# A change to a kernel

A Trainium2 kernel in Tile for eight cores. Each change is traced through the code before it is run; then its result is given, and at the end why.

## The inputs

From the reference program:

~~~python
D_MODEL = 1024
BATCH = 1
SEQ = 1024
DEPTH = 1
GLA_HEADS = 4
GLA_V = D_MODEL // 2
GLA_DV = GLA_V // GLA_HEADS
GLA_DK = GLA_DV // 2
GLA_QK = GLA_HEADS * GLA_DK
GLA_GATE_RANK = 16
GLA_GATE_NORMALIZER = 16.0
HGRN_HEADS = 4
HGRN_V = D_MODEL - GLA_V
HGRN_DV = HGRN_V // HGRN_HEADS
HGRN_DK = 128
HGRN_K = HGRN_HEADS * HGRN_DK
MIX_WIDTH = GLA_V + HGRN_V
CHUNK = 64
D_FF = 4 * D_MODEL
N_MOD = 6
EPS = 1e-6
IN_SPLITS = (GLA_QK, GLA_QK, GLA_V, GLA_GATE_RANK, GLA_V,
             HGRN_K, HGRN_K, HGRN_V, HGRN_V)
IN_WIDTH = sum(IN_SPLITS)
IN_OFFSETS = [int(o) for o in np.cumsum(IN_SPLITS)[:-1]]
kernel_name = "hymba_style_gla_hgrn2_adaln_layer"
_drawn_inputs = setup_float32
def setup_float32(seed: int = 0) -> dict:
    key = jax.random.key(0)
    ks = jax.random.split(key, 14)
    nrm = jax.random.normal
    f32 = jnp.float32
    return {
        "x": nrm(ks[0], (BATCH, SEQ, D_MODEL), f32),
        "c": nrm(ks[1], (BATCH, D_MODEL), f32),
        "w_ada": nrm(ks[2], (DEPTH, D_MODEL, N_MOD * D_MODEL), f32) * (D_MODEL ** -0.5),
        "b_ada": nrm(ks[3], (DEPTH, N_MOD * D_MODEL), f32) * 0.02,
        "w_in": nrm(ks[4], (DEPTH, D_MODEL, IN_WIDTH), f32) * (D_MODEL ** -0.5),
        "gla_gate_w2": nrm(ks[5], (DEPTH, GLA_GATE_RANK, GLA_QK), f32) * (GLA_GATE_RANK ** -0.5),
        "gla_gate_b2": nrm(ks[6], (DEPTH, GLA_QK), f32) * 0.02,
        "gla_norm_g": 1.0 + 0.02 * nrm(ks[7], (DEPTH, GLA_DV), f32),
        "hgrn_lb_logits": nrm(ks[8], (DEPTH + 1, HGRN_K), f32) * 0.1,
        "hgrn_norm_g": 1.0 + 0.02 * nrm(ks[9], (DEPTH, HGRN_DV), f32),
        "w_out": nrm(ks[10], (DEPTH, MIX_WIDTH, D_MODEL), f32) * (MIX_WIDTH ** -0.5),
        "w_mlp1": nrm(ks[11], (DEPTH, D_MODEL, D_FF), f32) * (D_MODEL ** -0.5),
        "w_mlp2": nrm(ks[12], (DEPTH, D_FF, D_MODEL), f32) * (D_FF ** -0.5),
        "final_norm_g": 1.0 + 0.02 * nrm(ks[13], (D_MODEL,), f32),
    }
def setup_float32(seed=0):
    import zlib
    import numpy as np
    out = dict(_drawn_inputs(seed))
    spreads = {}
    factors = {'gla_gate_b2': 8.0,
     'gla_norm_g': 8.0,
     'hgrn_lb_logits': 8.0,
     'hgrn_norm_g': 8.0,
     'final_norm_g': 2.838}
    for name, (base, spread) in spreads.items():
        noise = np.random.default_rng([zlib.crc32(name.encode()), seed]).standard_normal(out[name].shape)
        drawn = base * np.exp(spread * noise) if base else spread * noise
        out[name] = __import__('jax').numpy.asarray(drawn.astype(out[name].dtype))
    for name, factor in factors.items():
        out[name] = (out[name] * factor).astype(out[name].dtype)
    return out
def setup_inputs():
    return {k: jnp.asarray(v).astype(jnp.bfloat16) for k, v in setup_float32(0).items()}
~~~

## The kernel

This version passes the check below. Parts that the changes do not touch are left out, as marked.

~~~python
import ml_dtypes
import numpy as np
import concourse.bass as bass
import concourse.tile as tile
from concourse import mybir
from concourse.expressions import smax, smin
from concourse.libnrt import get_dma_mask_from_physical, logical_to_physical_core_id
from concourse.replica_groups import PhysicalAddress
from contextlib import ExitStack
F32 = mybir.dt.float32
BF16 = mybir.dt.bfloat16
ACT = mybir.ActivationFunctionType
ALU = mybir.AluOpType
AX = mybir.AxisListType
ENG = mybir.EngineType
ALL = ("core_a", "core_b", "hbm")
GROUPS = [list(range(8))]
EPS = 1e-6
def input_shard_spec():
    return {
        "c": (None, ALL),
        "w_ada": (None, ALL, None),
    }
def _core_table():
    tab = np.zeros((8, 128, 8), np.float32)
    for r in range(8):
        h = float(r >= 4)
        g = 1.0 - h
        tab[r, :, 0] = h
        tab[r, :, 1] = g
        tab[r, :, 3] = -h
        tab[r, :, 4] = np.log(1.0 if h else 0.25)
        tab[r, :, 6] = 1.0 if h else 1.0 / 16.0
        tab[r, :, 7] = -tab[r, :, 6]
    return tab
def kernel(tc, ins, outs):
# ... lines 37 to 52 left out
    odd = pid % 2
    def at(v, hi):
        return nc.s_assert_within(v, 0, hi)
    with ExitStack() as st:
        per = st.enter_context(tc.tile_pool(name="per", bufs=1))
        psA = st.enter_context(tc.tile_pool(name="psA", bufs=1, space=bass.MemoryType.PSUM))
        early = per
        def bank(nm, tag, dt=F32):
            return psA.tile([128, 512 if dt == F32 else 1024], dt, name=nm, tag=tag)
        def ptile(sh, dt, nm, **kw):
            return per.tile(list(sh), dt, name=nm, **kw)
# ... lines 64 to 67 left out
        prx = [ptile([128, 8, 64], F32, f"prx{h}") for h in range(2)]
        xT = [[ptile([128, 8, 4, 64], BF16, f"xT{h}{b}") for b in range(2)] for h in range(2)]
        every = [ptile([128, 8, (512, 256, 256)[q]], BF16, f"every{q}") for q in range(3)]
        ones = ptile([128, 128], BF16, "ones")
# ... lines 72 to 75 left out
        ms.enter_context(tc.manual_schedule(engines={ENG.PE, ENG.Activation, ENG.DVE, ENG.SP, ENG.Pool}))
        xo = ptile([128, 1024], BF16, "xo")
        nc.sync.dma_start(out=xo[0:64, :], in_=x[0, bass.ds(at(pid * 64, 448), 64), :])
        nc.gpsimd.dma_start(out=xo[64:128, :], in_=x[0, bass.ds(at(pid * 64 + 512, 960), 64), :])
        cst = ptile([128, 192], BF16, "cst")
        nc.sync.dma_start(out=cst[:], in_=cst_d[:, :])
        ident, mask = cst[:, 0:128], cst[:, 128:192]
        c_t = ptile([128, 1], BF16, "c_t")
        nc.sync.dma_start(out=c_t[:], in_=c[0, :].rearrange("(p o) -> p o", o=1))
# ... lines 85 to 88 left out
        tab = ptile([128, 8], F32, "tab")
        nc.gpsimd.dma_start(out=tab[:], in_=core_tab[bass.ds(pid, 1), :, :].rearrange("o p f -> (o p) f"))
        w2t = ptile([128, 128], BF16, "w2t")
        lrT = ptile([128, 8, 128], BF16, "lrT")
        b2t = ptile([1, 128], BF16, "b2t")
        nc.gpsimd.memset(w2t[:], 0.0)
        nc.gpsimd.memset(b2t[:], 0.0)
        nc.gpsimd.memset(lrT[:], 0.0)
        nc.gpsimd.dma_start(out=w2t[0:16, 0:64], in_=w2g[0, :, bass.ds(at(hd * 64, 192), 64)])
        nc.gpsimd.dma_start(out=b2t[:, 0:64], in_=b2g[:, bass.ds(at(hd * 64, 192), 64)])
        bada_t = ptile([48, 128], BF16, "bada_t")
        nc.gpsimd.dma_start(out=bada_t[:], in_=b_ada[0, :].rearrange("(j p) -> j p", p=128))
        cx = ExitStack()
        cc = cx.enter_context(tc.collective(
            replica_groups=GROUPS, shared_outs=[mg0[:], mg1[:], mT[0][:], mT[1][:], *(t[:] for p in xT for t in p),
                                               *(t[:, 1] for t in h2x), *(t[:] for t in prx), *(e[:] for e in every)], sems=15))
        big = []
        def after(i, j, why):
            tc.add_manual_dep(
                i.ins, j.ins.name,
                mybir.DependencyInfo(mybir.DependencyClass.Sync, mybir.DependencyReason.DATA), reason=why)
        def load(dst, src, depth=3):
            i = nc.sync.dma_start(out=dst, in_=src)
            big.append(i)
            if len(big) > depth:
                after(i, big[-1 - depth], "limit the loads in flight")
            return i
        def wcols(off, n):
            return w_in[0, :, bass.ds(at(off, 3600 - n), n)].rearrange("(k p) f -> p k f", p=128)
        wz = ptile([128, 8, 128], BF16, "wz")
        wq = ptile([128, 8, 128], BF16, "wq")
        wv = ptile([128, 8, 128], BF16, "wv")
        wg = ptile([128, 8, 128], BF16, "wg")
        nc.sync.dma_start(out=wz[:], in_=wcols(pid * 128 + 1552, 128))
        lbl = ptile([128, 2], BF16, "lbl")
        ng = ptile([128, 2], BF16, "ng")
        for i in range(2):
            nc.sync.dma_start(
                out=lbl[:, i:i + 1],
                in_=ins["hgrn_lb_logits"][i, bass.ds(at(hd * 128, 384), 128)].rearrange("(p o) -> p o", o=1))
        nc.sync.dma_start(out=ng[:, 0:1], in_=ins["gla_norm_g"][0, :].rearrange("(p o) -> p o", o=1))
        nc.sync.dma_start(out=ng[:, 1:2], in_=ins["hgrn_norm_g"][0, :].rearrange("(p o) -> p o", o=1))
        flagH, flagG = tab[:, 0:1], tab[:, 1:2]
        epsc = ptile([128, 1], F32, "epsc")
        nc.vector.memset(epsc[:], EPS)
        nc.scalar.preload_act_table_set("natural_log_exp_and_others")
        xs = ptile([128, 2], F32, "xs")
        sj = ptile([128, 1024], BF16, "sj")
        ct = ptile([128, 1], F32, "ct")
        nc.scalar.activation(sj[:, 0:512], xo[:, 0:512], ACT.Square, accum_out=xs[:, 0:1])
        nc.vector.scalar_tensor_tensor(sj[:, 512:], xo[:, 512:], 1.0, xo[:, 512:], ALU.mult, ALU.mult, accum_out=xs[:, 1:2])
        xr = ptile([128, 1], F32, "xr")
        nc.vector.tensor_tensor(xr[:], xs[:, 0:1], xs[:, 1:2], ALU.add)
        nc.scalar.activation(ct[:], c_t[:], ACT.Exp, scale=-1.0)
        nc.scalar.activation(xr[:], xr[:], ACT.Ln, scale=1.0 / 1024, bias=epsc[:])
        nc.scalar.activation(xr[:], xr[:], ACT.Exp, scale=-0.5)
        nc.vector.tensor_scalar(ct[:], ct[:], 1.0, None, op0=ALU.add)
        nc.vector.reciprocal(ct[:], ct[:])
        cs = ptile([128, 1], BF16, "cs")
        nc.vector.tensor_tensor(cs[:], c_t[:], ct[:], ALU.mult)
        xn = ptile([128, 1024], BF16, "xn")
        nc.vector.tensor_scalar(xn[:], xo[:], xr[:], None, op0=ALU.mult)
        def dummies(n):
            wm = bank(f"wm{len(warmed)}", "p2")
            warmed.append(n)
            for i in range(n):
                nc.tensor.matmul(wm[:, 0:128], ones[:], ones[:], start=True, stop=True)
        warmed = []
        dummies(50)
        pst = bank("pst", "p0", BF16)
        ptv = pst[:].rearrange("p (k c) -> p k c", k=8)
        for k in range(8):
            nc.tensor.transpose(ptv[:, k, :], xn[:, k * 128:(k + 1) * 128], ident)
        xnT = [ptile([128, 8, 64], BF16, f"xnT{h}") for h in range(2)]
        nc.vector.tensor_copy(xnT[0][:], ptv[:, :, 0:64])
        psm = bank("psm", "p4")
        for j in range(16):
            nc.tensor.matmul(psm[:, j:j + 1], wa0[:, j * 128:(j + 1) * 128], cs[:], start=True, stop=True)
        pslr = bank("pslr", "p3", BF16)
        plv = pslr[:].rearrange("p (k c) -> p k c", k=8)
        for k in range(8):
            nc.tensor.transpose(plv[0:16, k, :], wlr[:, k, :], ident)
        nc.scalar.copy(lrT[0:16, 0:4], plv[0:16, 0:4])
        nc.scalar.copy(lrT[0:16, 4:8], plv[0:16, 4:8])
        mp0 = ptile([128, 16], F32, "mp0")
        mp_i = nc.vector.tensor_copy(mp0[:], psm[:, 0:16])
        nc.vector.tensor_scalar(w2t[:], w2t[:], flagG, None, op0=ALU.mult)
        inc = cc.remote_dma_broadcast_einops(mg0[:], mp0[:], remote_sem=cc.sems[0], repeat="R p f -> S p R f")
        cc.wait_inc(cc.sems[0], inc, acquire=[mg0[:]])
        def x_send(h):
            for b in range(2):
                inc = cc.remote_dma_broadcast_einops(
                    xT[h][b][:].rearrange("p r k c -> p r (k c)"), xnT[h][:, b * 4:b * 4 + 4, :].rearrange("p k c -> p (k c)"),
                    remote_sem=cc.sems[4 + 2 * h + b], repeat="R p f -> S p R f")
                cc.wait_inc(cc.sems[4 + 2 * h + b], inc, acquire=[xT[h][b][:]])
        x_send(0)
        psb = bank("psb", "p5", BF16)
        nc.tensor.transpose(psb[:, 0:48], bada_t[:], ident[0:48, 0:48])
        bad = ptile([128, 48], F32, "bad")
        nc.vector.tensor_copy(bad[:], psb[:, 0:48])
        identH = ptile([128, 128], BF16, "identH")
        nc.vector.tensor_scalar(identH[:], ident, flagH, None, op0=ALU.mult)
        dummies(3)
        wze = ptile([128, 8, 128], BF16, "wze")
        for hh in range(2):
            psz = bank(f"psz{hh}", f"p{6 + hh}")
            dummies(2 * hh)
            pzv = psz[:].rearrange("p (k c) -> p k c", k=4)
            for k in range(4):
                nc.tensor.matmul(pzv[:, k, :], lrT[:, hh * 4 + k, :], w2t[:], start=(k == 0), stop=False)
            nc.tensor.matmul(psz[:], identH[:], wz[:, hh * 4:hh * 4 + 4, :].rearrange("p k c -> p (k c)"), start=False, stop=True)
            nc.scalar.copy(wze[:, hh * 4:hh * 4 + 4, :], pzv)
        mod0 = ptile([128, 16], F32, "mod0")
        nc.vector.tensor_reduce(mod0[:], mg0[:].rearrange("p r j -> p j r"), axis=AX.X, op=ALU.add)
        nc.vector.tensor_tensor(mod0[:], mod0[:], bad[:, 0:16], ALU.add)
        m_i = nc.vector.tensor_scalar(mod0[:, 8:16], mod0[:, 8:16], 1.0, None, op0=ALU.add)
        xoT = ptile([128, 8, 128], BF16, "xoT")
        pso = bank("pso", "p1", BF16)
        pov = pso[:].rearrange("p (k c) -> p k c", k=8)
        for k in range(8):
            nc.tensor.transpose(pov[:, k, :], xo[:, k * 128:(k + 1) * 128], ident)
        dummies(2)
        nc.vector.tensor_scalar(b2t[:], b2t[:], tab[0:1, 1:2], None, op0=ALU.mult)
        ones1 = ptile([1, 512], BF16, "ones1")
        nc.vector.memset(ones1[:], 1.0)
        scz = []
        for h in range(2):
            z = ptile([128, 4, 128], BF16, f"scz{h}")
            nc.vector.memset(z[:], 0.0)
            scz.append(z)
        def wqcols(off):
            return wcols(pid * 64 + mx * 64 + off, 64)
        i_ld = load(wq[:, :, 0:64], wqcols(g * 1296), depth=9)
        after(i_ld, mp_i, "behind the gather")
        load(wq[:, :, 64:128], wqcols(g * 1104 + 256), depth=9)
        load(wv[:], wcols(pid * 128 + g * 1552 + 512, 128), depth=9)
        i_wg = load(wg[:], wcols(pid * 128 + g * 1536 + 1040, 128), depth=9)
        grow = ptile([128, 512], BF16, "grow")
        for b in range(2):
            nc.sync.dma_start(
                out=grow[b * 64:(b + 1) * 64, :],
                in_=ins["final_norm_g"][b * 512:(b + 1) * 512].rearrange("(o f) -> o f", o=1).to_broadcast([64, 512]))
        wa1 = []
        for i in range(2):
            t = ptile([128, 2048], BF16, f"wa1_{i}")
            load(t[:], w_ada[0, :, 2048 + i * 2048:4096 + i * 2048])
            wa1.append(t)
        wo = [ptile([128, 4, 1024], BF16, f"wo{i}", tag=f"wo{i}") for i in range(2)]
        for i in range(4):
            load(wo[i // 2][:, (i % 2) * 2:(i % 2) * 2 + 2, :], w_out[0, i * 256:(i + 1) * 256, :].rearrange("(k p) f -> p k f", p=128))
        xm = [[ptile([128, 4, 512], BF16, f"xm{h}{b}") for b in range(2)] for h in range(2)]
        def x_mod(h, b, on_pool=(), which=range(4)):
            for i in which:
                k = b * 4 + i
                d = xm[h][b][:, i, :].rearrange("p (r c) -> p r c", r=8)
                if i == 3:
                    nc.scalar.activation(d, xT[h][b][:, :, i, :], ACT.Identity, scale=mod0[:, 8 + k:9 + k], bias=mod0[:, k:k + 1])
                else:
                    eng = nc.gpsimd if i in on_pool else nc.vector
                    eng.tensor_scalar(d, xT[h][b][:, :, i, :], mod0[:, 8 + k:9 + k], mod0[:, k:k + 1], op0=ALU.mult, op1=ALU.add)
        k4 = ptile([128, 8], F32, "k4")
        lb, ck, ab, nck, gain = (k4[:, i:i + 1] for i in range(5))
        def consts():
            lf32 = ptile([128, 2], F32, "lf32")
            nc.vector.tensor_copy(lf32[:], lbl[:])
            lm = ptile([128, 1], F32, "lm")
            nc.vector.tensor_tensor(lm[:], lf32[:, 0:1], lf32[:, 1:2], ALU.max)
            nc.vector.tensor_scalar(lf32[:], lf32[:], lm[:], None, op0=ALU.subtract)
            nc.scalar.activation(lf32[:], lf32[:], ACT.Exp)
            gf = ptile([128, 2], F32, "gf")
            nc.vector.tensor_copy(gf[:], ng[:])
            nc.vector.tensor_tensor(gf[:, 0:1], gf[:, 0:1], flagG, ALU.mult)
            nc.vector.scalar_tensor_tensor(gain, gf[:, 1:2], flagH, gf[:, 0:1], ALU.mult, ALU.add)
            ls = ptile([128, 1], F32, "ls")
            nc.vector.tensor_tensor(ls[:], lf32[:, 0:1], lf32[:, 1:2], ALU.add)
            nc.vector.reciprocal(ls[:], ls[:])
            nc.vector.scalar_tensor_tensor(lb, lf32[:, 0:1], ls[:], flagH, ALU.mult, ALU.mult)
            nc.vector.scalar_tensor_tensor(ck, lf32[:, 1:2], ls[:], flagH, ALU.mult, ALU.mult)
            nc.vector.tensor_tensor(ab, lb, flagG, ALU.add)
            nc.vector.tensor_scalar(nck, ck, -1.0, None, op0=ALU.mult)
        zp, qp, gp, vp = [None] * 2, [None] * 2, [None] * 2, [None] * 2
        def proj(w, h, nm, tag, bias=None, at=None):
            ps = bank(f"ps_{nm}{h}", tag)
            for k in range(8):
                nc.tensor.matmul(ps[:], w[:, k, :], xm[h][k // 4][:, k % 4, :], start=(k == 0), stop=(k == 7 and bias is None))
                if at is not None and k in at:
                    at[k]()
            if bias is not None:
                nc.tensor.matmul(ps[:], bias[:], ones1[:], start=False, stop=True)
            return ps
        def proj_v(h, rows, tag):
            if rows[0] == 0:
                vp[h] = bank(f"vp{h}", tag)
            for r in rows:
                for k in range(8):
                    nc.tensor.matmul(vp[h][:, r * 128:(r + 1) * 128], xm[h][k // 4][:, k % 4, r * 128:(r + 1) * 128], wv[:, k, :], start=(k == 0), stop=(k == 7))
        def sb(nm, h, dt=BF16, sh=(128, 512)):
            return ptile(sh, dt, f"{nm}{h}")
        SG, W, WG, LF, CUM, EP, EM, RHO, QR, KR, KT, V, U = ([None, None] for _ in range(13))
        mids = ptile([128, 17], F32, "mids")
        def z_a(h):
            SG[h] = sb("sg", h, F32)
            W[h] = sb("w", h, F32)
            nc.scalar.activation(SG[h][:], zp[h][:], ACT.Abs)
            def exp():
                nc.scalar.activation(SG[h][:], SG[h][:], ACT.Exp, scale=-1.0)
            def ln():
                nc.scalar.activation(SG[h][:], SG[h][:], ACT.Ln, bias=1.0)
            return exp, ln
        def z_w(h):
            nc.vector.scalar_tensor_tensor(W[h][:], zp[h][:], 0.0, SG[h][:], ALU.min, ALU.subtract)
        def z_b(h):
            LF[h] = sb("lf", h, F32)
            nc.scalar.activation(SG[h][:], W[h][:], ACT.Exp)
            nc.scalar.activation(LF[h][:], SG[h][:], ACT.Ln, scale=ck, bias=ab)
        def z_wg(h):
            WG[h] = sb("wgt", h, F32)
            nc.vector.tensor_scalar(WG[h][:], W[h][:], flagG, None, op0=ALU.mult)
        def z_scan(h):
            CUM[h] = sb("cum", h, F32)
            init = 0.0 if h == 0 else CUM[0][:, 511:512]
            nc.vector.tensor_tensor_scan(CUM[h][:], LF[h][:], WG[h][:], init, ALU.add, ALU.add)
            cv = CUM[h][:].rearrange("p (n c) -> p n c", c=64)
            mid = cv[:, :, 31:32]
            nc.gpsimd.tensor_copy(mids[:, 1 + h * 8:9 + h * 8].unsqueeze(2), mid)
            RHO[h] = sb("rho", h, F32, (128, 8))
            lo = 1 - h
            nc.gpsimd.tensor_tensor(RHO[h][:, lo:8], mids[:, 1 + h * 8 + lo:9 + h * 8], mids[:, h * 8 + lo:8 + h * 8], ALU.subtract)
        def z_sub(h, lo=0, n=512):
            cv = CUM[h][:, lo:lo + n].rearrange("p (n c) -> p n c", c=64)
            nc.vector.tensor_tensor(
                LF[h][:, lo:lo + n].rearrange("p (n c) -> p n c", c=64), cv, cv[:, :, 31:32].to_broadcast([128, n // 64, 64]), ALU.subtract)
        def z_em(h, lo=0, n=512):
            if lo == 0:
                EM[h] = sb("em", h)
            nc.scalar.activation(EM[h][:, lo:lo + n], LF[h][:, lo:lo + n], ACT.Exp, scale=tab[:, 7:8])
        def z_rho(h):
            lo = 1 - h
            nc.scalar.activation(RHO[h][:, lo:8], RHO[h][:, lo:8], ACT.Exp, scale=tab[:, 6:7])
        def z_ep(h, lo=0, n=512):
            if lo == 0:
                EP[h] = sb("ep", h)
            nc.scalar.activation(EP[h][:, lo:lo + n], LF[h][:, lo:lo + n], ACT.Exp, scale=tab[:, 6:7], bias=tab[:, 4:5])
        def k_ts(h):
            KR[h] = sb("kr", h)
            nc.gpsimd.tensor_scalar(KR[h][:], SG[h][:], nck, ck, op0=ALU.mult, op1=ALU.add)
        def k_a(h, eng):
            eng.scalar_tensor_tensor(KR[h][0:64, :], qp[h][64:128, :], tab[0:64, 1:2], KR[h][0:64, :], ALU.mult, ALU.add)
        def sigm(dst, src, scale):
            t = ptile([128, 512], F32, f"sgm_{dst.tensor.name}", tag="sgm", bufs=2)
            nc.scalar.activation(t[:], src, ACT.Exp, scale=scale)
            def rest():
                nc.scalar.activation(t[:], t[:], ACT.Ln, bias=1.0)
                nc.scalar.activation(dst, t[:], ACT.Exp, scale=-1.0)
            return rest
        def q_act(h):
            QR[h] = sb("qr", h)
            return sigm(QR[h][:], qp[h][:], tab[:, 3:4])
        def q_pre(h):
            nc.vector.tensor_tensor(QR[h][:], QR[h][:], qp[h][:], ALU.mult)
        def k_fin(h, lo=0, n=512):
            nc.vector.tensor_tensor(KR[h][:, lo:lo + n], KR[h][:, lo:lo + n], EM[h][:, lo:lo + n], ALU.mult)
        def q_fin(h):
            nc.vector.tensor_tensor(QR[h][:], QR[h][:], EP[h][:], ALU.mult)
        def v_evac(h, eng):
            V[h] = sb("v", h, BF16, (128, 4, 128))
            eng(V[h][:], vp[h][:].rearrange("p (r c) -> p r c", c=128))
        def g_act(h):
            U[h] = sb("u", h)
            sigm(U[h][:], gp[h][:], -1.0)()
        def g_mul(h):
            nc.vector.tensor_tensor(U[h][:], U[h][:], gp[h][:], ALU.mult)
        ktv = [None, None]
        def kt_pe(h):
            ktp = bank(f"ktp{h}", ("p2", "p6")[h], BF16)
            ktv[h] = ktp[:, 0:512].rearrange("p (r c) -> p r c", c=128)
            for r in range(4):
                nc.tensor.transpose(ktv[h][:, r, :], KR[h][:, r * 128:(r + 1) * 128], ident)
        def kt_ev(h, eng):
            KT[h] = sb("kt", h, BF16, (128, 4, 128))
            eng(KT[h][:], ktv[h])
        scv = [None, None]
        def sc_pe(h):
            scp = bank(f"scp{h}", f"p{6 + h}")
            scv[h] = scp[:, 0:256].rearrange("p (r c) -> p r c", c=64)
            for n in range(8):
                lo = (n % 2) * 64
                nc.tensor.matmul(scv[h][lo:lo + 64, n // 2, :], KR[h][:, n * 64:n * 64 + 64], QR[h][:, n * 64:n * 64 + 64], start=True, stop=True)
        def sc_ev(h):
            for lo in (0, 64):
                nc.vector.tensor_tensor(scz[h][lo:lo + 64, :, lo:lo + 64], scv[h][lo:lo + 64], mask[lo:lo + 64].unsqueeze(1).to_broadcast([64, 4, 64]), ALU.mult)
        up = [None, None]
        def u_pe(h):
            up[h] = []
            for par in range(2):
                lo = par * 64
                ub = bank(f"up{h}{par}", (("p4", "p0"), ("p5", "p0"))[h][par])
                uv = ub[:].rearrange("p (r c) -> p r c", c=128)
                for i in range(4):
                    nc.tensor.matmul(uv[:, i, :], KT[h][lo:lo + 64, i, :], V[h][lo:lo + 64, i, :], start=True, stop=True)
                up[h].append(uv)
        op = [None, None]
        Q = [None]
        TT = [[None] * 8, [None] * 8]
        def chain(h, fill):
            for n in range(8):
                u = up[h][n % 2][:, n // 2, :]
                Qn = ptile([128, 128], F32, f"Q{h}{n}", tag="Q", bufs=6)
                if h == 0 and n == 0:
                    nc.vector.tensor_copy(Qn[:], u)
                else:
                    T = ptile([128, 128], BF16, f"T{h}{n}", tag="T", bufs=8)
                    last = h == 1 and n == 7
                    def step():
                        nc.vector.scalar_tensor_tensor(Qn[:], Q[0], RHO[h][:, n:n + 1], u, ALU.mult, ALU.add)
# ... lines 404 to 416 left out
        def intra(h):
            op[h] = bank(f"op{h}", ("p2", "p4")[h])
            for i in range(4):
                nc.tensor.matmul(op[h][:, i * 128:i * 128 + 128], V[h][:, i, :], scz[h][:, i, :], start=(i == 0), stop=False)
        def inter(h):
            for n in range(8):
                if TT[h][n] is not None:
                    nc.tensor.matmul(op[h][:, n * 64:n * 64 + 64], TT[h][n][:], QR[h][:, n * 64:n * 64 + 64], start=False, stop=(n == 7))
        SQ = [None, None]
        def norm_a(h):
            SQ[h] = sb("sq", h)
            for q in (slice(0, 256), slice(256, 512)):
                nc.scalar.activation(SQ[h][:, q], op[h][:, q], ACT.Square)
        def norm_u(h):
            nc.vector.scalar_tensor_tensor(U[h][:], op[h][:], gain, U[h][:], ALU.mult, ALU.mult)
        ssp = [None, None]
        mix = [None, None]
        def norm_pe(h):
            ssp[h] = [bank(f"ssp{h}{q}", ("p0", ("p6", "p7")[h])[q]) for q in range(2)]
            for q in range(2):
                nc.tensor.matmul(ssp[h][q][:, 0:256], ones[:], SQ[h][:, q * 256:(q + 1) * 256], start=True, stop=True)
        def norm_ln(h):
            for q in range(2):
                nc.scalar.activation(W[h][:, q * 256:(q + 1) * 256], ssp[h][q][:, 0:256], ACT.Ln, scale=1.0 / 128, bias=epsc[:])
            for q in (slice(0, 256), slice(256, 512)):
                nc.scalar.activation(SQ[h][:, q], W[h][:, q], ACT.Exp, scale=-0.5)
        def norm_b(h):
            for q in (slice(0, 256), slice(256, 512)):
                mix[h] = nc.vector.tensor_tensor(U[h][:, q], U[h][:, q], SQ[h][:, q], ALU.mult)
            inc = cc.remote_dma_broadcast_einops(
                mT[h][:], U[h][:].rearrange("p (s f) -> p s f", s=8), remote_sem=cc.sems[2 + h], rearrange="R p S f -> S p R f")
            cc.wait_inc(cc.sems[2 + h], inc, acquire=[mT[h][:]])
        mod1 = ptile([128, 32], F32, "mod1")
        def mod_part():
            psm1 = bank("psm1", "p1")
            for j in range(32):
                nc.tensor.matmul(psm1[:, j:j + 1], wa1[j // 16][:, (j % 16) * 128:(j % 16 + 1) * 128], cs[:], start=True, stop=True)
            return psm1
        def mod_send(mp1):
            inc = cc.remote_dma_broadcast_einops(mg1[:], mp1[:], remote_sem=cc.sems[1], repeat="R p f -> S p R f")
            cc.wait_inc(cc.sems[1], inc, acquire=[mg1[:]])
        def mod_a():
            nc.vector.tensor_reduce(mod1[:], mg1[:].rearrange("p r j -> p j r"), axis=AX.X, op=ALU.add)
        def mod_b():
            nc.vector.tensor_tensor(mod1[:], mod1[:], bad[:, 16:48], ALU.add)
            nc.vector.tensor_scalar(mod1[:, 16:24], mod1[:, 16:24], 1.0, None, op0=ALU.add)
# ... lines 463 to 465 left out
        def out_pe(h, b):
            m0, n = groups[h][b]
            yp = bank(f"yp{h}{b}", (("p2", "p0", "p4", "p6"), ("p3", "p4"))[h][b])
            yv = yp[:, 0:64 * n].rearrange("p (m c) -> p m c", c=64)
            for i in range(n):
                for k in range(8):
                    lo = (m0 + i) * 128
                    nc.tensor.matmul(yv[:, i, :], wo[k // 4][:, k % 4, lo:lo + 128], mT[h][:, k, :], start=(k == 0), stop=(k == 7))
            ypv[h].append(yv)
        def out_x(h, b):
            rs = slice(h * 64, h * 64 + 64)
            m0, n = groups[h][b]
            if b == 0:
                s2[h] = ptile([128, 8, 64], BF16, f"s2{h}")
            for i in range(n):
                m = m0 + i
                nc.vector.scalar_tensor_tensor(x1T[:, m, rs], ypv[h][b][:, i, :], mod1[:, m:m + 1], xoT[:, m, rs], ALU.mult, ALU.add)
            nc.scalar.activation(s2[h][:, m0:m0 + n, :], x1T[:, m0:m0 + n, rs], ACT.Square)
        def out_ss(h, lo=0, n=8):
            if lo == 0:
                ssq[h] = bank(f"ssq{h}", "p0")
            for m in range(lo, lo + n):
                nc.tensor.matmul(ssq[h][:, 0:64], ones[:], s2[h][:, m, :], start=(m == 0), stop=(m == 7))
        r2 = [None, None]
        def out_ln(h):
            r2[h] = ptile([128, 64], F32, f"r2{h}")
            nc.scalar.activation(r2[h][:], ssq[h][:, 0:64], ACT.Ln, scale=1.0 / 1024, bias=epsc[:])
            nc.scalar.activation(r2[h][:], r2[h][:], ACT.Exp, scale=-0.5)
        x1s = [None, None]
        def out_pre(h):
            x1s[h] = ptile([128, 8, 64], F32, f"x1s{h}", tag="wq")
            for lo in (0, 4):
                nc.vector.tensor_tensor(
                    x1s[h][:, lo:lo + 4], x1T[:, lo:lo + 4, h * 64:h * 64 + 64],
                    mod1[:, 16 + lo:20 + lo].unsqueeze(2).to_broadcast([128, 4, 64]), ALU.mult)
        def out_norm(h):
            hn = ptile([128, 8, 64], F32, f"hn{h}", tag=("wv", "wg")[h])
            for lo in (0, 4):
                nc.vector.tensor_tensor(hn[:, lo:lo + 4], x1s[h][:, lo:lo + 4], r2[h][:].unsqueeze(1).to_broadcast([128, 4, 64]), ALU.mult)
                nc.vector.tensor_tensor(
                    h2x[h][:, 0, lo:lo + 4], hn[:, lo:lo + 4], mod1[:, 8 + lo:12 + lo].unsqueeze(2).to_broadcast([128, 4, 64]), ALU.add)
        def pair_send(dst, src, sem):
            for arm in tc.SwitchCoreId([ENG.Pool]):
                peer = logical_to_physical_core_id(arm.logical ^ 1, arm.node_id_4)
                m = get_dma_mask_from_physical(arm.pa.phys, peer)
                assert m == 0xFFFF
                pa = PhysicalAddress.from_phys(peer, node_id=arm.node_id_4)
                cc.remote_dma(dst, src, remote_sem=cc.sems[sem], pid=pa.pnc, routing_id=pa.rid, dma_engine_mask=m)
        def pair_wait(dst, sem):
            cc.wait_inc(cc.sems[sem], 16, acquire=[dst])
        uh = []
        nb = [0]
        def mlp1(h, js, sides, mid={}, sq=True):
            pu = bank(f"pu{nb[0]}", ("p2", "p1", "p6", "p2", "p1", "p2", "p1", "p6", "p3")[nb[0]])
            n = 64 * len(sides)
            w = len(js) * n
            pv = pu[:, 0:w].rearrange("p (j c) -> p j c", c=n)
            lo = sides[0] * 64
            for lo8 in (0, 4):
                for jj, j in enumerate(js):
                    for k in range(lo8, lo8 + 4):
                        nc.tensor.matmul(pv[:, jj, :], w1[j // 2][:, k, (j % 2) * 128:(j % 2 + 1) * 128],
                                         h2x[h][:, sides[0]:sides[-1] + 1, k, :], start=(jj == 0 and k == 0), stop=(jj == len(js) - 1 and k == 7))
                    if lo8 == 4 and jj in mid:
                        mid[jj]()
            ur = ptile([128, 512], BF16, f"ur{nb[0]}", tag=f"kt{nb[0] % 2}")
            nb[0] += 1
            uv = ur[:, 0:w].rearrange("p (j c) -> p j c", c=n)
            def square():
                nc.scalar.activation(ur[:, 0:w], pu[:, 0:w], ACT.Relu)
                if h == 0:
                    nc.scalar.activation(uh[h][:, js[0]:js[-1] + 1, lo:lo + n], uv, ACT.Square)
                else:
                    nc.vector.tensor_tensor(uh[h][:, js[0]:js[-1] + 1, lo:lo + n], uv, uv, ALU.mult)
            if sq:
                square()
            return square
        def mlp2(dst, h, j, m, lo, n, start, stop):
            nc.tensor.matmul(dst, w2[m // 4 * 4 + j // 4][:, j % 4, (m % 4) * 128:(m % 4 + 1) * 128], uh[h][:, j, lo:lo + n], start=start, stop=stop)
        pw = []
        xp = []
        def gated(h, b, src, eng):
            for i in range(4):
                m = b * 4 + i
                if eng is nc.scalar:
                    nc.scalar.activation(pw[h][:, m, :], src[:, i, :], ACT.Copy, scale=mod1[:, 24 + m:25 + m])
                else:
                    nc.vector.tensor_scalar(pw[h][:, m, :], src[:, i, :], mod1[:, 24 + m:25 + m], None, op0=ALU.mult)
        x2T = []
# ... lines 555 to 557 left out
        def fin_x(h):
            nc.vector.tensor_tensor(xp[h][:], x1T[:, :, h * 64:h * 64 + 64], prx[h][:], ALU.add)
        def fin_ev(h, m, src):
            nc.vector.scalar_tensor_tensor(x2T[h][:, m, :], src, mod1[:, 24 + m:25 + m], xp[h][:, m, :], ALU.mult, ALU.add)
        def fin_sq(h, lo, n):
            nc.scalar.activation(sq2[h][:, lo:lo + n, :], x2T[h][:, lo:lo + n, :], ACT.Square)
        def fin_pe(h, m):
            for o in (0, 64):
                nc.tensor.matmul(ssf[h][o:o + 64, 0:1], sq2[h][:, m, :], ones[:, 0:1], start=(m == 0), stop=(m == 7))
            o = (m // 4) * 64
            nc.tensor.transpose(pf[h][o:o + 64, (m % 4) * 128:(m % 4 + 1) * 128], x2T[h][:, m, :], ident)
        fin = [ptile([128, (512, 256, 256)[q]], BF16, f"fin{q}", tag=("kr0", "kr1", "ep0")[q]) for q in range(3)]
        rf = [ptile([128, 1], F32, f"rf{h}") for h in range(2)]
        def fin_r(h):
            nc.scalar.activation(rf[h][:], ssf[h][:, 0:1], ACT.Ln, scale=1.0 / 1024, bias=epsc[:])
            nc.scalar.activation(rf[h][:], rf[h][:], ACT.Exp, scale=-0.5)
        def fin_out(h, q, c0, n):
            nc.vector.scalar_tensor_tensor(fin[q][:], pf[h][:, c0:c0 + n], rf[h][:], grow[:, c0:c0 + n], ALU.mult, ALU.mult)
        def gather(dst, src, sem):
            for arm in tc.SwitchCoreId([ENG.Pool]):
                rank = arm.logical % 8
# ... lines 579 to 581 left out
                if rank == 0:
                    nc.gpsimd.tensor_copy(dst[:, 0, :], src)
                    inbound = 0
                    for o in range(1, 8):
                        m = get_dma_mask_from_physical(logical_to_physical_core_id(base + o, node), root)
                        inbound += bin(m).count("1")
                    cc.wait_inc(cc.sems[sem], inbound, acquire=[dst])
                else:
                    pa = PhysicalAddress.from_phys(root, node_id=node)
                    cc.remote_dma(
                        dst[:, rank, :], src, remote_sem=cc.sems[sem], pid=pa.pnc, routing_id=pa.rid,
                        dma_engine_mask=get_dma_mask_from_physical(arm.pa.phys, root))
        def write(h, src, c0, n):
            with tc.If(sp_pid == 0):
                for b in range(2):
                    lo = b * 512 + c0
                    nc.sync.dma_start(
                        out=out[0, h * 512:(h + 1) * 512, lo:lo + n].rearrange("(r j) f -> j r f", j=64),
                        in_=src[b * 64:(b + 1) * 64, :, :])
        dve, act = nc.vector.tensor_copy, nc.scalar.copy
        x_mod(0, 0)
        x_mod(0, 1, on_pool=(2,))
        ev_i = nc.scalar.copy(xnT[1][:], ptv[:, :, 64:128])
        after(i_wg, ev_i, "behind the gather")
        x_send(1)
        nc.gpsimd.memset(every[1][:, 4:8], 0.0)
        nc.gpsimd.memset(every[2][:, 0:2], 0.0)
        zp[0] = proj(wze, 0, "z", "p4", b2t)
        qp[0] = proj(wq, 0, "q", "p6")
        consts()
        nc.vector.tensor_copy(xoT[:], pov)
        for f in z_a(0):
            f()
        kx = [ptile([64, 512], BF16, f"kx{h}") for h in range(2)]
        def k_x(h):
            nc.scalar.activation(kx[h][:], qp[h][64:128, :], ACT.Copy, scale=tab[0:64, 1:2])
        def k_add(h):
            nc.gpsimd.tensor_tensor(KR[h][0:64, :], KR[h][0:64, :], kx[h][:], ALU.add)
        k_x(0)
        z_w(0)
        z_wg(0)
        z_b(0)
        k_ts(0)
        k_add(0)
        x_mod(1, 0)
        proj_v(0, (0, 1, 2, 3), "p0")
        v_evac(0, act)
        z_scan(0)
        for lo in (0, 256):
            z_sub(0, lo, 256)
        x_mod(1, 1, which=(0,))
        for lo in (0, 256):
            z_em(0, lo, 256)
            k_fin(0, lo, 256)
        z_rho(0)
        q_act(0)()
        z_ep(0)
        x_mod(1, 1, on_pool=(1, 2), which=(1, 2))
        def x13():
            nc.vector.tensor_scalar(
                xm[1][1][:, 3, :].rearrange("p (r c) -> p r c", r=8), xT[1][1][:, :, 3, :], mod0[:, 15:16], mod0[:, 7:8], op0=ALU.mult, op1=ALU.add)
        def kt0():
            kt_pe(0)
            kt_ev(0, dve)
            x13()
        def g0():
            gp[0] = proj(wg, 0, "g", "p3", at={4: kt0, 6: lambda: u_pe(0)})
        zp[1] = proj(wze, 1, "z", "p5", b2t, at={3: g0})
        g_act(0)
        za1 = []
        def qf():
            q_fin(0)
            sc_pe(0)
        psm1 = mod_part()
        mp1 = ptile([128, 32], F32, "mp1")
        chain(0, {1: lambda: q_pre(0), 3: qf, 5: lambda: (nc.scalar.copy(mp1[:], psm1[:, 0:32]), mod_send(mp1)), 6: lambda: sc_ev(0)})
        za1[:] = z_a(1)
        za1[0]()
        def mix0():
            intra(0)
            inter(0)
            norm_a(0)
            za1[1]()
            g_mul(0)
        qp[1] = proj(wq, 1, "q", "p7", at={3: mix0})
        norm_u(0)
        norm_pe(0)
# ... lines 669 to 673 left out
        mod_b()
        nc.gpsimd.memset(every[2][:, 2:8], 0.0)
        w1 = []
        for i in range(8):
            t = ptile([128, 8, 256], BF16, f"w1_{i}")
            i_ld = load(t[:], w_m1[0, :, bass.ds(at(odd * 2048 + i * 256, 3840), 256)].rearrange("(k p) f -> p k f", p=128))
            if i == 1:
                after(i_ld, mix[0], "let the exchange pass")
            w1.append(t)
        w2 = []
        for i in range(8):
            t = ptile([128, 4, 512], BF16, f"w2_{i}", tag=("xT00", "xT01", "xT10", "xT11", "wa1_0", "wa1_1", "xm10", "xm11")[i])
            load(t[:], w_m2[0, bass.ds(at(odd * 2048 + (i % 4) * 512, 3584), 512), (i // 4) * 512:(i // 4 + 1) * 512].rearrange(
                "(k p) f -> p k f", p=128))
            w2.append(t)
        z_b(1)
        k_ts(1)
        proj_v(1, (0, 1, 2, 3), "p1")
        z_scan(1)
        k_x(1)
        k_add(1)
        q_act(1)()
        def out0():
            for b in range(4):
                out_pe(0, b)
            for b in range(4):
                out_x(0, b)
        gp[1] = proj(wg, 1, "g", "p3", at={3: out0, 5: lambda: out_ss(0, 0, 6)})
        out_ss(0, 6, 2)
        out_pre(0)
        z_sub(1)
        v_evac(1, act)
        dummies(12)
        out_ln(0)
        z_em(1)
# ... lines 709 to 713 left out
        def kt1():
            kt_pe(1)
            kt_ev(1, dve)
            q_pre(1)
            q_fin(1)
        uh[:] = [ptile([128, 16, 128], BF16, f"uh{h}", tag=f"xm0{h}") for h in range(2)]
        mlp1(0, range(0, 8), (0,), mid={1: kt1, 7: lambda: u_pe(1)})
        g_act(1)
        mlp1(0, range(8, 12), (0,), mid={0: lambda: sc_pe(1)})
        chain(1, {2: lambda: sc_ev(1)})
        pair_wait(h2x[0][:, 1], 8)
        def inter1():
            intra(1)
            inter(1)
            norm_a(1)
            g_mul(1)
            norm_u(1)
        def ss1():
            norm_pe(1)
            norm_ln(1)
            norm_b(1)
# ... lines 735 to 738 left out
        def ya_pe(b, mid=None):
            y = bank(f"ya{b}", ("p5", "p7")[b])
            yv = y[:].rearrange("p (m c) -> p m c", c=128)
            for j0 in (0, 4, 8, 12):
                for i in range(4):
                    for j in range(j0, j0 + 4):
                        mlp2(yv[:, i, :], 0, j, b * 4 + i, 0, 128, i == 0 and j == 0, i == 3 and j == 15)
                if j0 == 4 and mid is not None:
                    mid()
            gated(0, b, yv[:, :, 64:128], nc.scalar)
            ya.append(yv)
# ... lines 750 to 752 left out
        def out1():
            for b in range(2):
                out_pe(1, b)
                out_x(1, b)
        def ss2():
            out_ss(1)
            out_pre(1)
            out_ln(1)
            out_norm(1)
            pair_send(h2x[1][:, 1], h2x[1][:, 0], 9)
# ... lines 763 to 821 left out
~~~

## The check

Each version is built for the chip and then run in the instruction-level simulator with its race detector on. The run must end, and the outputs must be finite and agree with the reference within bounds. A version can fail by a data race, a semaphore race, a deadlock, NaN or inf, wrong values, a read of memory that it has not written, or a refusal by the build. The simulator fills memory that was never written with NaN and refuses most reads of bytes that still belong to an earlier tile. Tile gives a tile its slot at its first write; tiles of one tag take their slots in the order in which the code first writes them, while other ready work may be reordered; a deadlock over slots is found when the kernel is built. The race detector takes semaphore waits and drains, with what follows from them, as order. Queue order serves between TensorE's matmuls and transposes, except in the row-tile case below; on another engine it does not order a compute instruction's write after an earlier compute instruction's read, whatever the distance. It also counts as data races, when nothing orders them, two engines on one PSUM bank and 32-partition quadrant, reads included; two matmuls from different row tiles of one tiling mode into one bank and quadrant; and two Pool instructions in which different Q7 cores both read or both write the same 16 partitions, the cores being counted from each operand's start partition. A wait on an engine's compute instruction covers its earlier compute instructions. Most reads of SBUF or PSUM bytes last written under another tensor's name are refused, padding included.

## Change 1, to the kernel above

~~~diff
--- before.py
+++ after.py
@@ -147,31 +147,39 @@
         cs = ptile([128, 1], BF16, "cs")
         nc.vector.tensor_tensor(cs[:], c_t[:], ct[:], ALU.mult)
         xn = ptile([128, 1024], BF16, "xn")
-        nc.vector.tensor_scalar(xn[:], xo[:], xr[:], None, op0=ALU.mult)
-        def dummies(n):
-            wm = bank(f"wm{len(warmed)}", "p2")
+        for lo in (0, 512):
+            nc.vector.tensor_scalar(xn[:, lo:lo + 512], xo[:, lo:lo + 512], xr[:], None, op0=ALU.mult)
+        def dummies(n, tag="p2"):
+            wm = bank(f"wm{len(warmed)}", tag)
             warmed.append(n)
             for i in range(n):
                 nc.tensor.matmul(wm[:, 0:128], ones[:], ones[:], start=True, stop=True)
         warmed = []
-        dummies(50)
-        pst = bank("pst", "p0", BF16)
-        ptv = pst[:].rearrange("p (k c) -> p k c", k=8)
-        for k in range(8):
-            nc.tensor.transpose(ptv[:, k, :], xn[:, k * 128:(k + 1) * 128], ident)
-        xnT = [ptile([128, 8, 64], BF16, f"xnT{h}") for h in range(2)]
-        nc.vector.tensor_copy(xnT[0][:], ptv[:, :, 0:64])
+        dummies(54)
         psm = bank("psm", "p4")
         for j in range(16):
             nc.tensor.matmul(psm[:, j:j + 1], wa0[:, j * 128:(j + 1) * 128], cs[:], start=True, stop=True)
+        mp0 = ptile([128, 16], F32, "mp0")
+        mp_i = nc.vector.tensor_copy(mp0[:], psm[:, 0:16])
+        pst = [bank("pst0", "p0", BF16), bank("pst1", "p2", BF16)]
+        ptv = [p[:, 0:512].rearrange("p (k c) -> p k c", k=4) for p in pst]
+        xnT = [ptile([128, 8, 64], BF16, f"xnT{h}") for h in range(2)]
+        for b in range(2):
+            for k in range(4):
+                lo = (b * 4 + k) * 128
+                nc.tensor.transpose(ptv[b][:, k, :], xn[:, lo:lo + 128], ident)
+            nc.vector.tensor_copy(xnT[0][:, b * 4:b * 4 + 4], ptv[b][:, :, 0:64])
         pslr = bank("pslr", "p3", BF16)
         plv = pslr[:].rearrange("p (k c) -> p k c", k=8)
         for k in range(8):
             nc.tensor.transpose(plv[0:16, k, :], wlr[:, k, :], ident)
         nc.scalar.copy(lrT[0:16, 0:4], plv[0:16, 0:4])
         nc.scalar.copy(lrT[0:16, 4:8], plv[0:16, 4:8])
-        mp0 = ptile([128, 16], F32, "mp0")
-        mp_i = nc.vector.tensor_copy(mp0[:], psm[:, 0:16])
+        xoT = ptile([128, 8, 128], BF16, "xoT")
+        pso = bank("pso", "p1", BF16)
+        pov = pso[:].rearrange("p (k c) -> p k c", k=8)
+        for k in range(8):
+            nc.tensor.transpose(pov[:, k, :], xo[:, k * 128:(k + 1) * 128], ident)
         nc.vector.tensor_scalar(w2t[:], w2t[:], flagG, None, op0=ALU.mult)
         inc = cc.remote_dma_broadcast_einops(mg0[:], mp0[:], remote_sem=cc.sems[0], repeat="R p f -> S p R f")
         cc.wait_inc(cc.sems[0], inc, acquire=[mg0[:]])
@@ -182,17 +190,23 @@
                     remote_sem=cc.sems[4 + 2 * h + b], repeat="R p f -> S p R f")
                 cc.wait_inc(cc.sems[4 + 2 * h + b], inc, acquire=[xT[h][b][:]])
         x_send(0)
+        ones1 = ptile([1, 512], BF16, "ones1")
+        nc.gpsimd.memset(ones1[:], 1.0)
+        scz = []
+        for h in range(2):
+            z = ptile([128, 4, 128], BF16, f"scz{h}")
+            nc.gpsimd.memset(z[:], 0.0)
+            scz.append(z)
         psb = bank("psb", "p5", BF16)
         nc.tensor.transpose(psb[:, 0:48], bada_t[:], ident[0:48, 0:48])
         bad = ptile([128, 48], F32, "bad")
         nc.vector.tensor_copy(bad[:], psb[:, 0:48])
         identH = ptile([128, 128], BF16, "identH")
         nc.vector.tensor_scalar(identH[:], ident, flagH, None, op0=ALU.mult)
-        dummies(3)
         wze = ptile([128, 8, 128], BF16, "wze")
         for hh in range(2):
             psz = bank(f"psz{hh}", f"p{6 + hh}")
-            dummies(2 * hh)
+            dummies(2 * hh, "p5")
             pzv = psz[:].rearrange("p (k c) -> p k c", k=4)
             for k in range(4):
                 nc.tensor.matmul(pzv[:, k, :], lrT[:, hh * 4 + k, :], w2t[:], start=(k == 0), stop=False)
@@ -202,20 +216,8 @@
         nc.vector.tensor_reduce(mod0[:], mg0[:].rearrange("p r j -> p j r"), axis=AX.X, op=ALU.add)
         nc.vector.tensor_tensor(mod0[:], mod0[:], bad[:, 0:16], ALU.add)
         m_i = nc.vector.tensor_scalar(mod0[:, 8:16], mod0[:, 8:16], 1.0, None, op0=ALU.add)
-        xoT = ptile([128, 8, 128], BF16, "xoT")
-        pso = bank("pso", "p1", BF16)
-        pov = pso[:].rearrange("p (k c) -> p k c", k=8)
-        for k in range(8):
-            nc.tensor.transpose(pov[:, k, :], xo[:, k * 128:(k + 1) * 128], ident)
-        dummies(2)
+        nc.vector.tensor_copy(xoT[:], pov)
         nc.vector.tensor_scalar(b2t[:], b2t[:], tab[0:1, 1:2], None, op0=ALU.mult)
-        ones1 = ptile([1, 512], BF16, "ones1")
-        nc.vector.memset(ones1[:], 1.0)
-        scz = []
-        for h in range(2):
-            z = ptile([128, 4, 128], BF16, f"scz{h}")
-            nc.vector.memset(z[:], 0.0)
-            scz.append(z)
         def wqcols(off):
             return wcols(pid * 64 + mx * 64 + off, 64)
         i_ld = load(wq[:, :, 0:64], wqcols(g * 1296), depth=9)
@@ -248,20 +250,21 @@
                     eng.tensor_scalar(d, xT[h][b][:, :, i, :], mod0[:, 8 + k:9 + k], mod0[:, k:k + 1], op0=ALU.mult, op1=ALU.add)
         k4 = ptile([128, 8], F32, "k4")
         lb, ck, ab, nck, gain = (k4[:, i:i + 1] for i in range(5))
-        def consts():
-            lf32 = ptile([128, 2], F32, "lf32")
+        lf32 = ptile([128, 2], F32, "lf32")
+        def consts_a():
             nc.vector.tensor_copy(lf32[:], lbl[:])
             lm = ptile([128, 1], F32, "lm")
             nc.vector.tensor_tensor(lm[:], lf32[:, 0:1], lf32[:, 1:2], ALU.max)
             nc.vector.tensor_scalar(lf32[:], lf32[:], lm[:], None, op0=ALU.subtract)
             nc.scalar.activation(lf32[:], lf32[:], ACT.Exp)
+        def consts_b():
             gf = ptile([128, 2], F32, "gf")
             nc.vector.tensor_copy(gf[:], ng[:])
-            nc.vector.tensor_tensor(gf[:, 0:1], gf[:, 0:1], flagG, ALU.mult)
-            nc.vector.scalar_tensor_tensor(gain, gf[:, 1:2], flagH, gf[:, 0:1], ALU.mult, ALU.add)
             ls = ptile([128, 1], F32, "ls")
             nc.vector.tensor_tensor(ls[:], lf32[:, 0:1], lf32[:, 1:2], ALU.add)
+            nc.vector.tensor_tensor(gf[:, 0:1], gf[:, 0:1], flagG, ALU.mult)
             nc.vector.reciprocal(ls[:], ls[:])
+            nc.vector.scalar_tensor_tensor(gain, gf[:, 1:2], flagH, gf[:, 0:1], ALU.mult, ALU.add)
             nc.vector.scalar_tensor_tensor(lb, lf32[:, 0:1], ls[:], flagH, ALU.mult, ALU.mult)
             nc.vector.scalar_tensor_tensor(ck, lf32[:, 1:2], ls[:], flagH, ALU.mult, ALU.mult)
             nc.vector.tensor_tensor(ab, lb, flagG, ALU.add)
@@ -269,12 +272,12 @@
         zp, qp, gp, vp = [None] * 2, [None] * 2, [None] * 2, [None] * 2
         def proj(w, h, nm, tag, bias=None, at=None):
             ps = bank(f"ps_{nm}{h}", tag)
+            if bias is not None:
+                nc.tensor.matmul(ps[:], bias[:], ones1[:], start=True, stop=False)
             for k in range(8):
-                nc.tensor.matmul(ps[:], w[:, k, :], xm[h][k // 4][:, k % 4, :], start=(k == 0), stop=(k == 7 and bias is None))
+                nc.tensor.matmul(ps[:], w[:, k, :], xm[h][k // 4][:, k % 4, :], start=(k == 0 and bias is None), stop=(k == 7))
                 if at is not None and k in at:
                     at[k]()
-            if bias is not None:
-                nc.tensor.matmul(ps[:], bias[:], ones1[:], start=False, stop=True)
             return ps
         def proj_v(h, rows, tag):
             if rows[0] == 0:
@@ -286,28 +289,39 @@
             return ptile(sh, dt, f"{nm}{h}")
         SG, W, WG, LF, CUM, EP, EM, RHO, QR, KR, KT, V, U = ([None, None] for _ in range(13))
         mids = ptile([128, 17], F32, "mids")
+        H2 = (slice(0, 256), slice(256, 512))
         def z_a(h):
             SG[h] = sb("sg", h, F32)
             W[h] = sb("w", h, F32)
-            nc.scalar.activation(SG[h][:], zp[h][:], ACT.Abs)
+            qs = H2 if h == 0 else (slice(0, 512),)
+            for q in qs:
+                nc.scalar.activation(SG[h][:, q], zp[h][:, q], ACT.Abs)
             def exp():
-                nc.scalar.activation(SG[h][:], SG[h][:], ACT.Exp, scale=-1.0)
+                for q in qs:
+                    nc.scalar.activation(SG[h][:, q], SG[h][:, q], ACT.Exp, scale=-1.0)
             def ln():
-                nc.scalar.activation(SG[h][:], SG[h][:], ACT.Ln, bias=1.0)
+                for q in qs:
+                    nc.scalar.activation(SG[h][:, q], SG[h][:, q], ACT.Ln, bias=1.0)
             return exp, ln
         def z_w(h):
-            nc.vector.scalar_tensor_tensor(W[h][:], zp[h][:], 0.0, SG[h][:], ALU.min, ALU.subtract)
+            for q in H2 if h == 0 else (slice(0, 512),):
+                nc.vector.scalar_tensor_tensor(W[h][:, q], zp[h][:, q], 0.0, SG[h][:, q], ALU.min, ALU.subtract)
         def z_b(h):
             LF[h] = sb("lf", h, F32)
-            nc.scalar.activation(SG[h][:], W[h][:], ACT.Exp)
-            nc.scalar.activation(LF[h][:], SG[h][:], ACT.Ln, scale=ck, bias=ab)
+            qs = H2 if h == 0 else (slice(0, 512),)
+            for q in qs:
+                nc.scalar.activation(SG[h][:, q], W[h][:, q], ACT.Exp)
+            for q in qs:
+                nc.scalar.activation(LF[h][:, q], SG[h][:, q], ACT.Ln, scale=ck, bias=ab)
         def z_wg(h):
             WG[h] = sb("wgt", h, F32)
             nc.vector.tensor_scalar(WG[h][:], W[h][:], flagG, None, op0=ALU.mult)
         def z_scan(h):
             CUM[h] = sb("cum", h, F32)
             init = 0.0 if h == 0 else CUM[0][:, 511:512]
-            nc.vector.tensor_tensor_scan(CUM[h][:], LF[h][:], WG[h][:], init, ALU.add, ALU.add)
+            for q in H2 if h == 0 else (slice(0, 512),):
+                nc.vector.tensor_tensor_scan(CUM[h][:, q], LF[h][:, q], WG[h][:, q], init, ALU.add, ALU.add)
+                init = CUM[h][:, 255:256]
             cv = CUM[h][:].rearrange("p (n c) -> p n c", c=64)
             mid = cv[:, :, 31:32]
             nc.gpsimd.tensor_copy(mids[:, 1 + h * 8:9 + h * 8].unsqueeze(2), mid)
@@ -600,17 +614,18 @@
                         in_=src[b * 64:(b + 1) * 64, :, :])
         dve, act = nc.vector.tensor_copy, nc.scalar.copy
         x_mod(0, 0)
+        consts_a()
         x_mod(0, 1, on_pool=(2,))
-        ev_i = nc.scalar.copy(xnT[1][:], ptv[:, :, 64:128])
-        after(i_wg, ev_i, "behind the gather")
+        for b in range(2):
+            nc.scalar.copy(xnT[1][:, b * 4:b * 4 + 4], ptv[b][:, :, 64:128])
         x_send(1)
         nc.gpsimd.memset(every[1][:, 4:8], 0.0)
         nc.gpsimd.memset(every[2][:, 0:2], 0.0)
         zp[0] = proj(wze, 0, "z", "p4", b2t)
         qp[0] = proj(wq, 0, "q", "p6")
-        consts()
-        nc.vector.tensor_copy(xoT[:], pov)
-        for f in z_a(0):
+        za0 = z_a(0)
+        consts_b()
+        for f in za0:
             f()
         kx = [ptile([64, 512], BF16, f"kx{h}") for h in range(2)]
         def k_x(h):
@@ -623,12 +638,13 @@
         z_b(0)
         k_ts(0)
         k_add(0)
-        x_mod(1, 0)
         proj_v(0, (0, 1, 2, 3), "p0")
-        v_evac(0, act)
+        gp[0] = proj(wg, 0, "g", "p3")
         z_scan(0)
         for lo in (0, 256):
             z_sub(0, lo, 256)
+        x_mod(1, 0, on_pool=(2,))
+        v_evac(0, act)
         x_mod(1, 1, which=(0,))
         for lo in (0, 256):
             z_em(0, lo, 256)
@@ -637,16 +653,12 @@
         q_act(0)()
         z_ep(0)
         x_mod(1, 1, on_pool=(1, 2), which=(1, 2))
-        def x13():
-            nc.vector.tensor_scalar(
-                xm[1][1][:, 3, :].rearrange("p (r c) -> p r c", r=8), xT[1][1][:, :, 3, :], mod0[:, 15:16], mod0[:, 7:8], op0=ALU.mult, op1=ALU.add)
         def kt0():
             kt_pe(0)
             kt_ev(0, dve)
-            x13()
-        def g0():
-            gp[0] = proj(wg, 0, "g", "p3", at={4: kt0, 6: lambda: u_pe(0)})
-        zp[1] = proj(wze, 1, "z", "p5", b2t, at={3: g0})
+            nc.vector.tensor_scalar(
+                xm[1][1][:, 3, :].rearrange("p (r c) -> p r c", r=8), xT[1][1][:, :, 3, :], mod0[:, 15:16], mod0[:, 7:8], op0=ALU.mult, op1=ALU.add)
+        zp[1] = proj(wze, 1, "z", "p5", b2t, at={1: kt0, 3: lambda: u_pe(0)})
         g_act(0)
         za1 = []
         def qf():
~~~

### Trace

1. The diff, hunk by hunk.
 - `xn` is written in two halves. `dummies` gains a tag, and 54 run on p2. `psm` (p4) and the `mp0` copy move first. `pst` splits into `pst0` (p0) and `pst1` (p2). The `pso` (p1) transposes move up.
 - The `ones1` and `scz` memsets move to Pool. `dummies(3)` and `dummies(2)` go, and `dummies(2 * hh, "p5")` takes p5.
 - The `xoT` copy moves up. `consts` splits in two, and `proj` puts its bias matmul first.
 - `z_a`, `z_w`, `z_b` and `z_scan` work in halves for h=0.
 - `xnT[1]` is copied in two parts. The edge `after(i_wg, ev_i)` goes. `gp[0]`, `v_evac(0)` and `x_mod(1, 0)` move, `x13` is inlined, and kt0 and u_pe hang on zp[1] at k=1 and k=3.

2. Split transposes. For b=0, k=0..3 read `xn` columns 0, 128, 256, 384 and write `ptv[0][:, k, :]`. For b=1 the columns are 512..896. Each `ptv` covers 512 bf16, 1024 of the bank's 2048 bytes. Every transpose has a unit step and an even run, so the Trainium skill's two-slot rule for 2-byte transposes leaves each element at its own address. The readers take `[:, :, 0:64]` and `[:, :, 64:128]`, all of it written. `wm0` wrote 512 bytes of p2, and all 1024 bytes that are read carry the name `pst1`.

3. Does `pst1` on p2 deadlock? The p2 order is wm0, pst1, then ktp0, since the small dummies left p2. The last reader of `pst1` is the ACT copy to `xnT[1]`, printed well before `kt_pe(0)`. Before that copy ACT holds the Identity of `x_mod(0, 0)`, the Exp of `consts_a` and the Identity of `x_mod(0, 1)`. These need `mod0`, `xT[0]` and `lbl`, and none needs p2. Had the dummies for hh=1 stayed on p2, PE would have stood before `zp[0]` awaiting ACT. On p5 they wait only for `bad`'s DVE read of `psb`. `dummies(0, "p5")` makes a tile with no write, so it takes no slot.

4. Other banks.
 - p0: pst0, vp0, up01. `vp0` waits for the ACT copy of `pst0`, and up01 waits for `v_evac(0)`, printed before zp[1].
 - p1: pso, psm1, with the xoT copy between them.
 - p3: pslr, ps_g0, ps_g1. The lrT copies precede ps_g0, and `g_mul(0)` precedes ps_g1.
 - p4: psm, ps_z0, up00. The zp[0] readers all precede.
 - p5: psb, wm2, ps_z1.
 No ring appears.

5. Does the early `mp0` copy hold anything up? DVE order is cs, xn, mp0, xnT[0]. PE order is dummies, psm, transposes, and psm needs `cs` and `wa0` only. `mp_i` is bound before `after(i_ld, mp_i, ...)`. The send of `mp0` still precedes its wait on `cc.sems[0]`.

6. Pool memsets. They sit behind the sends and waits of `x_send(0)`. No peer's send of `mp0` or of `x_send(0)` depends on `ones1` or `scz`, so a core blocked there still receives. `ones1` (partition 0) and `scz` are SBUF tiles, legal for Pool. Every operand starts at partition 0, so no two Q7 cores share a 16-partition block. The next users, the bias matmul and `sc_ev`/`intra`, come later in the text and take Tile's semaphores.

7. Bias first in `proj`. For zp[0] the K=1 matmul of `b2t` and `ones1` has start=True over 128 partitions and 512 columns. It clears and sets the whole bank. Then k=0..7 run with start=False and k=7 stops, so the sum is the same. With bias None, k=0 starts. Could K=1 and K=128 count as two row tiles of one mode? They are different tile sizes, not two row positions of one mode, and both begin at row 0. Inside ps_z1 the injected work writes p2, p4 and p0, so its bits in p5 survive. `b2t`'s scaling by `tab[0:1, 1:2]` is printed before.

8. Constants. `consts_a` writes `lf32`, and ACT applies Exp in place. `consts_b` then forms `ls`, its reciprocal, `gain`, `lb`, `ck`, `ab`. The flagG product on `gf[:, 0:1]` still precedes `gain`. `z_b` and `k_ts`, which read ck, ab and nck, come after.

9. Halves of z for h=0. Abs 0:256 and 256:512 are followed by Exp and Ln on both. DVE `z_w` on the first half reads ps_z0 while ACT might read the same bank. That read needs SG's Ln on the first half, and a wait on it covers both Abs reads, which are the last ACT uses of the bank. `z_wg` and `k_ts` read whole tiles after both halves.

10. Scan. On trip 0, init is 0.0 and columns 0..255 are written. On trip 1, init is `CUM[0][:, 255:256]`. The skill says the DRAIN does not protect a same-engine scalar read, so a semaphore is owed. Tile records the RAW on CUM and emits it, as for h=1's `CUM[0][:, 511:512]`. For h=1 there is one trip, and the reassigned init is unused. The running sum is unchanged.

11. Moved xm and V work. Pool order is k_ts, k_add, the mids copy, RHO's difference, then `x_mod(1, 0)` i=2. Its inputs arrived under the Pool wait in `x_send(1)`. ACT does i=3 and then `v_evac(0)`. `V[0]` is first read by `u_pe(0)` at zp[1] k=3, later in the text. `xm[1][1][:, 3]` is read by PE at k=7 and written by DVE in kt0 at k=1, so the write comes first. At k=1 PE transposes KR, which needs `k_fin(0)`, printed earlier. DVE's kt_ev then waits on those transposes only, with no return edge.

12. Removed edge to `i_wg`. It held the wg load behind an ACT copy. `wg` is a tile of its own whose first reader, gp[0], gets the DMA's semaphore. The later tenant hn1 waits for wg's matmul readers. Only timing changes. `load(..., depth=9)` keeps its place in `big`.

13. Space: no new SBUF tile. `lf32` moved scope only, and `gf`, `ls`, `lm` remain. The unseen parts of `chain` and of the lines after norm_pe(0) are left aside.

14. Weighing: no fault was found. The riskiest new access is `pst1` in p2, held until the ACT copy to `xnT[1]`, and `dummies(2 * hh, "p5")` closes it. Next is the scan's `init = CUM[h][:, 255:256]`, closed by Tile's RAW semaphore. The forecast is a pass.

Verdict before the run: it passes the check (chance of passing: 88 in 100).

### Result

The version passed the check.

## Why change 1 passed

A near version deadlocked:

~~~text
concourse.bass_interp.DeadlockException: Deadlock detected!
Tile wm2_447 (needed by I-448, InstMatmult from kernel.py::156) is waiting for a slot of tag 'p2' of pool 'psA' (bufs=1); all of that tag's slots are held by pst1_384.
If the tiles on a line above must be live at the same time, raise bufs= for their tag or give some of them another tag.
Core 0, ins I-449, InstMatmult from kernel.py::156 deadlocked waiting for instruction I-448, InstMatmult from kernel.py::156 to start in instruction I-449
Core 0, ins I-450, InstMatmult from kernel.py::212 deadlocked waiting for instruction I-449, InstMatmult from kernel.py::156 to start in instruction I-450
[cut]
~~~

From that version to this one:

~~~diff
--- before.py
+++ after.py
@@ -150,6 +150,6 @@
         for lo in (0, 512):
             nc.vector.tensor_scalar(xn[:, lo:lo + 512], xo[:, lo:lo + 512], xr[:], None, op0=ALU.mult)
-        def dummies(n):
-            wm = bank(f"wm{len(warmed)}", "p2")
+        def dummies(n, tag="p2"):
+            wm = bank(f"wm{len(warmed)}", tag)
             warmed.append(n)
             for i in range(n):
@@ -207,5 +207,5 @@
         for hh in range(2):
             psz = bank(f"psz{hh}", f"p{6 + hh}")
-            dummies(2 * hh)
+            dummies(2 * hh, "p5")
             pzv = psz[:].rearrange("p (k c) -> p k c", k=4)
             for k in range(4):
@@ -294,10 +294,7 @@
             SG[h] = sb("sg", h, F32)
             W[h] = sb("w", h, F32)
-            if h == 0:
-                for q in H2:
-                    nc.vector.tensor_scalar(SG[h][:, q], zp[h][:, q], 0.0, None, op0=ALU.abs_max)
-            else:
-                nc.scalar.activation(SG[h][:], zp[h][:], ACT.Abs)
             qs = H2 if h == 0 else (slice(0, 512),)
+            for q in qs:
+                nc.scalar.activation(SG[h][:, q], zp[h][:, q], ACT.Abs)
             def exp():
                 for q in qs:
~~~

The easiest place to break was bank p2. `pst1` now lives there until its last reader, the ACT copy into `xnT[1]`, which is printed after `x_mod(0, 1, on_pool=(2,))`.

The near version kept `dummies(2 * hh)` on p2. For hh=0 it writes nothing, so `wm1` takes no slot. For hh=1, `wm2` must wait for `pst1`. The message says so: `wm2_447` waits for a slot of tag 'p2', held by `pst1_384`, and I-450 stands behind the dummies I-448 and I-449 on the PE queue.

The message as shown is cut before the rest of the ring, but the printed code gives it: the `psz1` matmuls sit behind the dummies. The ACT copy `nc.scalar.copy(wze[:, hh * 4:hh * 4 + 4, :], pzv)` for hh=1 needs those matmuls. The ACT copy that would free `pst1` is printed after that one, on the same engine under `manual_schedule`.

`dummies(2 * hh, "p5")` breaks the ring. There `wm2` needs only the DVE copy of `psb` into `bad`, which depends on nothing behind the dummies. The next user of p2 is `ktp0`, printed after the `xnT[1]` copies.

That p2 has one slot (`bufs=1`) and that `pst1` holds it comes from the message; that the slot is freed only after the last reader of `pst1` is how Tile releases a tile. The change to Abs in the near diff has no part in this message.

On a chip. No chip run of this version is shown, and a pass in the simulator leaves that open.

The trace in hindsight. Step 3 decided it, and named the right line. Its account of the alternative stops short: it lists ACT work before the `xnT[1]` copy but omits the `wze` copy for hh=1, so "PE would have stood before `zp[0]` awaiting ACT" misses that PE stands before the `psz1` matmuls, for ever.

Step 6 is false in "behind the sends and waits": `cc.wait_inc` executes nothing here and holds no engine, so no Pool wait for these arrivals precedes the memsets.

Step 11 is false in "under the Pool wait in `x_send(1)`": the reader of `xT[1][0]` itself waits, through `acquire=`.

Step 7's argument on row tiles was a guess; the pass settles only that the checker accepts the bias matmul first. The left-out lines of `chain` are not traced, as step 13 says.

To carry over. When a PSUM tile moves to another tag and its last reader is printed much later, look for every writer of that tag in between, warm-up matmuls included, and check whether work queued behind that writer feeds an instruction ahead of the last reader on its engine.
